# A change to a kernel

A Trainium2 kernel in raw Bass. Each change is traced through the code before it is run; then its result is given, and at the end why.

## The inputs

From the reference program:

~~~python
D_MODEL = 1024
BATCH = 1
SEQ = 256
DEPTH = 2
N_A_LAYERS = max(1, DEPTH // 2)
N_B_LAYERS = DEPTH - N_A_LAYERS
D_RNN = 1536
N_RNN_BLOCKS = 16
RNN_BLOCK = D_RNN // N_RNN_BLOCKS
CONV_WIDTH = 4
RGLRU_C = 8.0
D_FF = -(-8 * D_MODEL // (3 * 256)) * 256
N_HEADS = 16
N_KV_GROUPS = 4
HEADS_PER_GROUP = N_HEADS // N_KV_GROUPS
D_QK = 96
D_V = 64
ROPE_DIMS = D_QK // 4
ROPE_THETA = 500000.0
CMP_BLOCK = 32
CMP_STRIDE = 16
CMP_HIDDEN = 256
SEL_BLOCK = 64
SEL_TOPK = 8
WINDOW = 512
Q_BLOCK = 128
N_BRANCH = 3
EPS = 1e-6
N_MIXERS = 2
N_A = (DEPTH + 1) // N_MIXERS
N_B = DEPTH // N_MIXERS
S5_WIDTH = D_MODEL
S5_GROUP = 16
S5_GROUPS = S5_WIDTH // S5_GROUP
S5_STATE = 64
S5_CHUNK = 128
S5_DT_MIN = 1e-3
S5_DT_MAX = 1e-1
N_HEADS_2 = 8
HEAD_DIM = D_MODEL // N_HEADS_2
ATTN_WIDTH = N_HEADS_2 * HEAD_DIM
MOBA_BLOCK = 256
MOBA_TOPK = 3
ROT_DIM = HEAD_DIM // 4
D_FF_2 = 2816
MACARON_WEIGHT = 0.5
_drawn_inputs = setup_inputs
def setup_inputs(seed=0):
    out = dict(first_inputs(seed))
    for name, value in second_inputs(seed + 1).items():
        if name != "x":
            out[name + "_2"] = value
    return out
def setup_inputs(seed=0):
    import zlib
    import numpy as np
    out = dict(_drawn_inputs(seed))
    spreads = {}
    factors = {'norm_g': 3.683,
     'a_conv_b': 3.6,
     'a_b_ra': 8.0,
     'a_b_ix': 8.0,
     'kv_norm_g': 8.0,
     'cmp_pos_k': 8.0,
     'cmp_pos_v': 3.093,
     'b_gate_bias': 8.0,
     'ffn_norm_2': 3.506,
     'mix_norm_2': 5.904,
     's5_a_re_2': 8.0,
     's5_b_re_2': 2.892,
     's5_b_im_2': 2.913,
     's5_c_re_2': 2.963,
     's5_c_im_2': 2.906,
     'moba_q_norm_2': 8.0,
     'moba_k_norm_2': 8.0}
    for name, (base, spread) in spreads.items():
        noise = np.random.default_rng([zlib.crc32(name.encode()), seed]).standard_normal(out[name].shape)
        drawn = base * np.exp(spread * noise) if base else spread * noise
        out[name] = __import__('jax').numpy.asarray(drawn.astype(out[name].dtype))
    for name, factor in factors.items():
        out[name] = (out[name] * factor).astype(out[name].dtype)
    return out
~~~

## The kernel

This version passes the check below. Parts that the changes do not touch are left out, as marked.

~~~python
from contextlib import ExitStack
import numpy as np
import concourse.bass as bass
import concourse.mybir as mybir
ALU = mybir.AluOpType
ACT = mybir.ActivationFunctionType
AX = mybir.AxisListType
F32 = mybir.dt.float32
F32R = mybir.dt.float32r
I32 = mybir.dt.int32
P = 128
T = 256
D = 1024
KT = D // P
# ... lines 15 to 19 left out
GT = 3
# ... lines 21 to 42 left out
ST = 32
CH = 64
LC = T // CH
POW = LC + 1
# ... lines 47 to 60 left out
def layer_plan():
    return [
        dict(kind="rglru", gain="norm_00", scale=1.0),
        dict(kind="ffn", gain="norm_01", scale=1.0),
        dict(kind="nsa", gain="kv", scale=1.0),
        dict(kind="ffn", gain="norm_11", scale=1.0),
        dict(kind="final", gain=None, scale=1.0),
        dict(kind="ffn", gain="ffn_00", scale=0.5),
        dict(kind="s5", gain="mix_0", scale=1.0),
        dict(kind="ffn", gain="ffn_01", scale=0.5),
        dict(kind="ffn", gain="ffn_10", scale=0.5),
        dict(kind="moba", gain="mix_1", scale=1.0),
        dict(kind="ffn", gain="ffn_11", scale=0.5),
# ... lines 74 to 82 left out
def number_phases(phases):
    units, at = [], {k: 0 for k in HALF}
    hg = 0
    for n, ph in enumerate(phases):
        ph["u0"] = len(units)
        ph["norm"] = ph["hw"] = n
        ph["hg"] = hg if ph["gain"] else None
        hg += ph["gain"] is not None
        ph["next"] = phases[n + 1]["gain"] if n + 1 < len(phases) else None
        ph["next_hg"] = hg
# ... lines 93 to 97 left out
    ffns, after = [], False
    for ph in phases:
# ... lines 100 to 102 left out
        after = after or ph["kind"] == "nsa"
    ffns[0]["prep"] = ffns[1]["tables"] = True
    return units
def two_blocks(nc, ins, out, phases):
    units = number_phases(phases)
    n_halves = 2 * len(units)
    with ExitStack() as ctx:
        def sem(name):
            return ctx.enter_context(nc.semaphore(name))
# ... lines 112 to 132 left out
        hg_hi = sb("hg_hi", [P, KT, T], F32R)
        hg_lo = sb("hg_lo", [P, KT, T], F32R)
# ... lines 135 to 143 left out
        rstd = sb("rstd", [P, T])
# ... lines 145 to 160 left out
        bank = [nc.alloc_psum_tensor(f"bank{b}", [P, 512], F32) for b in range(8)]
# ... lines 162 to 186 left out
        for ph in phases:
# ... lines 188 to 333 left out
        for ph in phases:
# ... lines 335 to 339 left out
        class Attention:
# ... lines 341 to 352 left out
            def step(self, n):
# ... lines 354 to 359 left out
            def o_tile(self, group, b):
                tiles = slice(2 * group, 2 * group + 2) if self.nsa else slice(4 * group, 4 * group + 4)
                return tiles, slice(P * b, P * b + P)
# ... lines 363 to 368 left out
        for ph in phases:
# ... lines 370 to 374 left out
        s5_ident = s5_par[:, 3 * ST + CH:3 * ST + CH + P]
# ... lines 376 to 384 left out
        bp_s = [prep.sb(f"bp{i}", [P, 2, 4, LC, 32]) for i in range(2)]
# ... lines 386 to 394 left out
        u_s = s5.sb("u_s", [P, KT, T])
        over_u4 = s5.at
        u4_s = s5.sb("u4_s", [P, KT, 4, CH])
# ... lines 398 to 401 left out
        s5_late = Region(over_u4, after_ffn)
        glu = s5_late.sb("glu", [P, 2, KT, T], F32R)
        out_hi, out_lo = glu[:, 0], glu[:, 1]
        sig_s = s5_late.sb("sig_s", [P, 2, 2, T])
        s5_par_in = sem("s5_par_in")
        turn_made = sem("turn_made")
        lam_made = sem("lam_made")
        powers_made = sem("powers_made")
        pool_step = sem("pool_step")
        cb_in = [sem(f"cb_in{i}") for i in range(2)]
        cp_made = sem("cp_made")
        bp_made = sem("bp_made")
        prep_done = sem("prep_done")
        ba_kept = sem("ba_kept")
        k_made = sem("k_made")
        ba_spilled = [sem(f"ba_spilled{i}") for i in range(2)]
        ca_spilled = [sem(f"ca_spilled{i}") for i in range(2)]
        k_spilled = [sem(f"k_spilled{i}") for i in range(2)]
        turns_pool = sem("turns_pool")
        abs_made = sem("abs_made")
        table_made = sem("table_made")
        ba_in = [sem(f"ba_in{i}") for i in range(3)]
        ca_in = [sem(f"ca_in{i}") for i in range(4)]
# ... lines 425 to 435 stand in the diff
        gated = sem("gated")
        outhi_made = sem("outhi_made")
        outlo_made = sem("outlo_made")
        ba_dram = nc.dram_tensor("s5_ba", (KT, P, 2 * 4 * P), F32, kind="Internal").ap()
        ca_dram = nc.dram_tensor("s5_ca", (KT, P, 2 * 4 * P), F32, kind="Internal").ap()
        k_dram = nc.dram_tensor("s5_kernel", (KT * P, P), F32, kind="Internal").ap()
        def z_banks(r):
            return (bank[0], bank[1]) if r % 2 == 0 else (bank[2], bank[3])
        def y_bank(r):
            return bank[(7, 4)[r % 2]]
        def by_chunk(x):
            return x.rearrange("p k (c s) -> p k c s", s=LC)
        block = ctx.enter_context(nc.Block())
        @block.sync
        def _(sp):
            def load(unit, it=0, row_step=0):
                kind, row = units[unit]
                size = 2 * HALF[kind]
                if unit >= RAW:
                    sp.wait_ge(lo_made, 2 * (unit - RAW) + 2 + 2 * row_step * it)
                src = ins[kind]
                if row_step:
                    src = src[bass.ds(row + row_step * it, 1)].rearrange("a p n -> p (a n)")
                else:
                    src = src[row]
# ... lines 461 to 483 left out
        def _(pool):
# ... lines 485 to 593 left out
            def s5_weights(ph):
# ... lines 595 to 605 left out
                for kt in range(KT):
                    i = kt % 2
                    tiles = slice(4 * kt, 4 * kt + 4)
# ... lines 609 to 621 left out
                    shape = [P, 4, LC - 1, 32]
                    b_re, b_im = (bp_s[i][:, part, :, 0:1, :].broadcast_to(shape) for part in range(2))
                    w_re, w_im = (w[:, tiles, :, None].broadcast_to(shape) for w in (lp_re, lp_im))
                    out_re, out_im = bp_s[i][:, 0, :, 1:LC, :], bp_s[i][:, 1, :, 1:LC, :]
                    tmp = prep_tmp[:, :, 0:LC - 1, :]
# ... lines 627 to 635 left out
            def load_m(r):
                k_rows = k_dram.rearrange("(a c) n -> c a n", c=32)
                for row in range(LC):
                    pool.dma_start(m_slot[r % 2][32 * row:32 * row + 32, :, 32 * (LC - 1 - row):P],
                                   k_rows[:, 8 * r:8 * r + 8, 0:32 * (row + 1)]).then_inc(m_in[r % 2], 16)
# ... lines 641 to 703 left out
        def _(act):
            act.dma_start(vec[:, :], ins["vec"]).then_inc(consts_in, 16)
            act.dma_start(h[:, :, :], ins["x"]).then_inc(x_in, 16)
            def split_hi(half, it=0):
# ... lines 708 to 714 left out
                act.activation(w_hi[s][:, 0:n], raw[r][:, c * n:(c + 1) * n], ACT.Copy).then_inc(hi_made, 1)
            def make_hg_hi(gain_name, m):
                act.activation(hg_hi[:, m, :], h[:, m, :], ACT.Copy, scale=gain(gain_name, m)).then_inc(hghi_made, 1)
# ... lines 718 to 738 left out
            def ffn_phase(ph):
                half0 = 2 * ph["u0"]
                pairs0 = PAIRS * ph["f"]
                def pair(p, it=0):
# ... lines 743 to 752 left out
                    act.activation(hid_hi[:, bass.ds(p * 2 * T + 4 * T * it, 2 * T)] if p else hid_hi[:, 0:2 * T],
                                   hid_f[:, :], ACT.Copy).then_inc(hidhi_made, 1)
# ... lines 755 to 767 left out
            def keep_weights(kt):
# ... lines 769 to 775 left out
                for part in range(2):
                    act.activation(ba_sb[i][:, part, :, :], bank[5 + part][:, :].rearrange("p (q n) -> p q n", q=4), ACT.Copy)\
# ... lines 778 to 782 left out
            def rglru_phase(ph):
                half0 = 2 * ph["u0"]
                def gates(g):
# ... lines 786 to 799 left out
                    if g == 0:
                        act.activation(minus_sp8[:, :], sp4[:, :], ACT.Copy, scale=-2.0).then_inc(rexp_made, 1)
                        act.wait_ge(rexp_made, 1)
                    for q in range(GT):
                        act.activation(rec_s[:, GT * g + q, :], r[:, q, :], ACT.Exp,
                                       scale=minus_sp8[:, GT * g + q:GT * g + q + 1]).then_inc(rexp_made, 1)
                    act.wait_ge(rexp_made, GT * g + GT + 1)
                    for q in range(GT):
                        act.activation(r[:, q, :], r[:, q, :], ACT.Tanh,
                                       scale=sp4[:, GT * g + q:GT * g + q + 1]).then_inc(tanh_made, 1)
                    act.wait_ge(tanh_made, GT * g + GT)
                    act.activation(rt[:, :, :], r[:, :, :], ACT.Sqrt).then_inc(rroot_made, 1)
                def hi_of_rec(g):
# ... lines 813 to 815 left out
                    act.activation(rec_hi[:, GT * g:GT * g + GT, :], rec_f(g), ACT.Copy).then_inc(rechi_made, 1)
                for j in range(2 * RT):
# ... lines 818 to 820 left out
                    if j > RT and j % 2:
# ... lines 822 to 824 left out
                        act.activation(y, y, ACT.Gelu_apprx_tanh).then_inc(y_made, 1)
# ... lines 826 to 833 left out
            def attention(att, after_first=None):
                def exps(n):
                    job, branch, group, b, keys = att.step(n)
# ... lines 837 to 841 left out
                def keep(n):
                    job, branch, group, b, keys = att.step(n)
# ... lines 844 to 847 left out
                    for kt in range(b + 1):
                        act.activation(att.prob_t[n % 2][:, kt, :, :], bank[5 + kt][:, :].rearrange("p (i q) -> p i q", i=4),
                                       ACT.Copy).then_inc(prob_kept, 1)
                def hi_of_o(job):
# ... lines 852 to 855 left out
                    act.activation(att.o_hi[:, tiles, tokens], bank[(7, 4)[job % 2]][:, 0:width].rearrange("p (a q) -> p a q", q=P),
                                   ACT.Copy).then_inc(ohi_made, 1)
# ... lines 858 to 867 left out
            def nsa_phase(ph):
                half0 = 2 * ph["u0"]
                base = proj_n["nsa"]
                def hi_of_blocks(dst, src, made):
                    act.wait_ge(blk_made, made)
                    act.activation(dst[:, :, :], src[:, :, :], ACT.Copy).then_inc(blkhi_made, 1)
                for j in range(52):
# ... lines 875 to 878 left out
                    if 2 <= j < 10:
                        act.activation(hq_hi[:, j - 2, :], h[:, j - 2, :], ACT.Copy, scale=gain("norm_10", j - 2)).then_inc(hqhi_made, 1)
# ... lines 881 to 884 left out
                    if j == 33:
                        for side in range(2):
                            act.wait_ge(half_used, half0 + 26 + 8 * side)
                            act.activation(hid_t[:, side, :], bank[side][0:NG * NC, 0:T], ACT.Gelu_apprx_tanh).then_inc(cmp_gelu, 1)
                    if j == 44:
                        s5_lambda()
                    if j >= 34 and j < 50 and j % 2:
                        u = (j - 34) // 2
                        act.wait_ge(proj_read, base + 11 + u + 1)
                        act.activation(qr_s[0:96, 2 * u:2 * u + 2, :], q_s[0:96, 2 * u:2 * u + 2, :], ACT.Copy).then_inc(q_copied, 1)
# ... lines 895 to 898 left out
                def compressed_probs():
                    for b in range(2):
                        act.wait_ge(pc_turned, b + 1)
                        act.activation(prob_c[:, b, :, :], bank[5 + b][:, :].rearrange("p (g q) -> p g q", g=NG), ACT.Copy).then_inc(pc_kept, 1)
                attention(Attention("nsa"), compressed_probs)
                project(ph, half0 + 52, 1)
            def moba_phase(ph):
                half0 = 2 * ph["u0"]
                for j in range(24):
# ... lines 908 to 911 left out
                    if j < 16 and j % 2:
# ... lines 913 to 915 left out
                            act.wait_ge(qkms_made, u - 1)
                        act.activation(qk_sq[u % 2][:, :, :], qk_f[u % 2][:, :, :], ACT.Square).then_inc(qksq_made, 1)
                        act.activation(qk_s[:, 2 * u:2 * u + 2, :], qk_f[u % 2][:, :, :], ACT.Copy,
                                       scale=gain("q_gain" if u < 4 else "k_gain", 0)).then_inc(q_copied, 1)
                    if j == 17:
                        act.wait_ge(qkms_made, 8)
                        act.activation(qk_rms[:, :, :], bank[5][:, 0:32].rearrange("p (b n) -> p b n", b=2), ACT.Sqrt,
                                       bias=eps[:, :], scale=float(D // P)).then_inc(qkrms_made, 1)
                attention(Attention("moba"))
                project(ph, half0 + 24, 1)
            def s5_lambda():
                act.wait_ge(turn_made, 1)
                act.wait_ge(pool_const, 3)
                act.activation(s5_lim[:, :], s5_turn[:, :], ACT.Sin, scale=TWO_PI).then_inc(lam_made, 1)
                act.activation(s5_lre[:, :], s5_tmp[:, :], ACT.Sin, scale=-TWO_PI, bias=half_pi[:, :]).then_inc(lam_made, 1)
            def s5_table():
                act.wait_ge(turns_pool, 1)
                act.activation(cos_t[:, :, :], sin_t[:, :, :], ACT.Abs).then_inc(abs_made, 1)
                act.wait_ge(abs_made, 1)
                act.activation(sin_t[:, :, :], sin_t[:, :, :], ACT.Sin, scale=TWO_PI).then_inc(table_made, 1)
                act.activation(cos_t[:, :, :], cos_t[:, :, :], ACT.Sin, scale=-TWO_PI, bias=half_pi[:, :]).then_inc(table_made, 1)
                act.activation(decay[:, :, 1:CH], mag4[:, :, None].broadcast_to([P, ST, CH - 1]), ACT.Copy).then_inc(table_made, 1)
            def s5_phase(ph):
                half0 = 2 * ph["u0"]
# ... lines 940 to 969 stand in the diff
                for mp in range(4):
                    split(12 + mp, 13 + mp)
                    act.wait_ge(half_used, half0 + 13 + mp)
                    if mp >= 2:
                        act.wait_ge(gated, mp - 1)
                    for mm in range(2):
                        act.activation(sig_s[:, mp % 2, mm, :], bank[GLU_BANKS[2 * mp + mm]][:, 0:T], ACT.Sigmoid).then_inc(glu_sig, 1)
                    act.wait_ge(gated, mp + 1)
                    act.activation(out_hi[:, 2 * mp:2 * mp + 2, :], u_s[:, 2 * mp:2 * mp + 2, :], ACT.Copy).then_inc(outhi_made, 1)
                project(ph, half0 + 16, 1)
            act.wait_ge(x_in, 16)
            act.wait_ge(consts_in, 16)
            for m in range(KT):
                make_hg_hi(phases[0]["gain"], m)
                if m == 0:
                    split_hi(0)
            for half in range(1, SPLIT):
                split_hi(half)
            for ph in phases:
                if ph["kind"] == "ffn":
                    ffn_phase(ph)
                elif ph["kind"] == "final":
                    root(ph["norm"])
# ... lines 993 to 1004 left out
        def _(dve):
# ... lines 1006 to 1013 left out
            def make_hg_lo(gain_name, hg, m):
                dve.wait_ge(hghi_made, KT * hg + m + 1)
                dve.scalar_tensor_tensor(hg_lo[:, m, :], h[:, m, :], gain(gain_name, m),
                                         hg_hi[:, m, :].bitcast(F32), ALU.mult, ALU.subtract).then_inc(hg_made, 1)
            def invert(norm):
                dve.wait_ge(rms_made, norm + 1)
                dve.reciprocal(rstd[:, :], rms[:, :]).then_inc(rstd_made, 1)
                dve.wait_ge(rstd_made, norm + 1)
            halves_added = [0]
            def twice(row):
                return row[:, None, :].broadcast_to([P, 2, T])
            def two(x):
                return x.rearrange("p (a t) -> p a t", a=2)
            def add_to_h(ph, m, psum):
                dve.scalar_tensor_tensor(h[:, m, :], psum[:, T:2 * T], ph["scale"], h[:, m, :], ALU.mult, ALU.add).then_inc(h_half, 1)
                halves_added[0] += 1
                dve.wait_ge(h_half, halves_added[0])
                dve.scalar_tensor_tensor(h[:, m, :], psum[:, 0:T], ph["scale"], h[:, m, :], ALU.mult, ALU.add)\
# ... lines 1032 to 1050 left out
            def ffn_phase(ph):
                half0 = 2 * ph["u0"]
                pairs0 = PAIRS * ph["f"]
                def pair(p, it=0):
# ... lines 1055 to 1061 left out
                    dve.tensor_tensor(two(gate_s[:, :]), two(gate[:, :]), twice(rstd), ALU.mult).then_inc(gate_scaled, 1)
# ... lines 1063 to 1065 left out
                    dve.tensor_tensor(two(up_s[:, :]), two(up[:, :]), twice(rstd), ALU.mult).then_inc(up_scaled, 1)
# ... lines 1067 to 1071 left out
                    at = bass.ds(p * 2 * T + 4 * T * it, 2 * T) if p else slice(0, 2 * T)
# ... lines 1073 to 1126 left out
            def rglru_phase(ph):
# ... lines 1128 to 1166 left out
                for j in range(2 * RT):
# ... lines 1168 to 1170 left out
                    if j < RT and j % 2:
# ... lines 1172 to 1177 left out
                        dve.tensor_tensor(xb[:, m % (2 * GT):m % (2 * GT) + 2, 4:4 + T], two(bank[m // 2 % 4][:, :]), twice(rstd),
                                          ALU.mult).then_inc(xb_made, 1)
                    if j > RT and j % 2:
                        u = (j - RT) // 2
                        dve.wait_ge(half_used, half0 + j + 1)
                        dve.tensor_tensor(y_gelu[:, 2 * u:2 * u + 2, :], two(bank[j // 2 % 4][:, :]), twice(rstd), ALU.mult)\
# ... lines 1184 to 1206 left out
            def attention(att, after_first=None):
                def mask(n):
                    job, branch, group, b, keys = att.step(n)
# ... lines 1210 to 1231 left out
                def factor(n):
                    job, branch, group, b, keys = att.step(n)
# ... lines 1234 to 1264 left out
            def nsa_phase(ph):
                half0 = 2 * ph["u0"]
                base = proj_n["nsa"]
                def blocks(dst, src, rows, col, groups, pos):
                    windows = src[rows].rearrange("p g (n j) -> p g n j", j=CS)
                    n_rows = rows.stop - rows.start
                    for part in range(2):
                        dve.tensor_tensor(
                            dst[rows, CS * part:CS * part + CS, col:col + groups * NC].rearrange("p j (g n) -> p j g n", g=groups),
                            windows[:, :, part:part + NC, :].rearrange("p g n j -> p j g n"),
                            pos[rows, CS * part:CS * part + CS][:, :, None, None].broadcast_to([n_rows, CS, groups, NC]), ALU.add)\
# ... lines 1276 to 1282 left out
                for j in range(52):
# ... lines 1284 to 1291 left out
                    if j < 14 and j % 2:
                        u = j // 2
                        rows = P if u == 2 else 96
                        dve.wait_ge(half_used, half0 + j + 1)
                        dve.tensor_tensor(targets[u], two(bank[u % 4][0:rows, :]), rstd[0:rows, None, :].broadcast_to([rows, 2, T]),
# ... lines 1297 to 1304 left out
                    if j == 7:
                        dve.wait_ge(tabs_in, 32)
                        dve.wait_ge(proj_read, base + 3)
                        blocks(blk_k, kc_raw, slice(0, P), 0, NG, na_small[:, 0:CB])
                    if j == 11:
                        dve.wait_ge(blklo_made, 1)
                        own(dve.memset(blk_v[:, :, :], 0.0))
                        for e in range(2):
                            blocks(blk_v, vc_raw, slice(64 * e, 64 * e + 64), 2 * NC * e, 2, na_small[:, CB:2 * CB])
# ... lines 1314 to 1329 left out
                    if j == 38:
# ... lines 1331 to 1334 left out
                        for i in range(4):
                            rows = slice(32 * i, 32 * i + 32)
                            dve.tensor_copy(vc_s[rows, :, i, :], bank[6][rows, 0:NG * 64].rearrange("p (g v) -> p g v", g=NG))\
                               .then_inc(cmp_kept, 1)
                    if j >= 34 and j < 50 and j % 2:
                        u = (j - 34) // 2
                        dve.wait_ge(half_used, half0 + j + 1)
                        dve.scalar_tensor_tensor(q_s[0:96, 2 * u:2 * u + 2, :], two(bank[u % 4][0:96, :]), 96.0 ** -0.5,
                                                 rstd[0:96, None, :].broadcast_to([96, 2, T]), ALU.mult, ALU.mult).then_inc(proj_read, 1)
# ... lines 1344 to 1350 left out
                dve.tensor_tensor(gate_f[:, :], bank[4][0:48, 0:T], rstd[0:48, :], ALU.mult).then_inc(logits_scaled, 1)
# ... lines 1352 to 1377 left out
            def moba_phase(ph):
                half0 = 2 * ph["u0"]
                for j in range(24):
# ... lines 1381 to 1384 left out
                    if j < 16 and j % 2:
# ... lines 1386 to 1389 left out
                        dve.tensor_tensor(qk_f[u % 2][:, :, :], two(bank[u % 4][:, :]), twice(rstd), ALU.mult).then_inc(qkf_made, 1)
# ... lines 1391 to 1401 left out
                for u in range(4):
# ... lines 1403 to 1405 left out
                    dve.tensor_tensor(k, k, two(bank[u][:, :]), ALU.mult).then_inc(k_scaled, 1)
# ... lines 1407 to 1451 left out
                         dve.tensor_copy(pc_re[:, :, 0], s5_kre[:, :]),
                         dve.tensor_scalar(pc_in[:, :, 0], s5_kim[:, :], -1.0, None, ALU.mult),
                         dve.tensor_tensor(mag4[:, :], s5_mag[:, :], s5_mag[:, :], ALU.mult)])
                several([dve.tensor_tensor(mag4[:, :], mag4[:, :], mag4[:, :], ALU.mult)])
                for n in range(2):
                    several([dve.tensor_tensor(lp_re[:, :, n + 1], lp_re[:, :, n], re, ALU.mult),
                             dve.tensor_tensor(t0, lp_im[:, :, n], im, ALU.mult),
                             dve.tensor_tensor(lp_im[:, :, n + 1], lp_re[:, :, n], im, ALU.mult),
                             dve.tensor_tensor(t1, lp_im[:, :, n], re, ALU.mult)])
                    several([dve.tensor_tensor(lp_re[:, :, n + 1], lp_re[:, :, n + 1], t0, ALU.subtract),
                             dve.tensor_tensor(lp_im[:, :, n + 1], lp_im[:, :, n + 1], t1, ALU.add)])
                for n in range(POW - 1):
                    several([dve.tensor_tensor(pc_re[:, :, n + 1], pc_re[:, :, n], re, ALU.mult),
                             dve.tensor_tensor(t0, pc_in[:, :, n], im, ALU.mult),
                             dve.tensor_tensor(pc_in[:, :, n + 1], pc_in[:, :, n], re, ALU.mult),
                             dve.tensor_tensor(t1, pc_re[:, :, n], im, ALU.mult)])
                    several([dve.tensor_tensor(pc_re[:, :, n + 1], pc_re[:, :, n + 1], t0, ALU.add),
                             dve.tensor_tensor(pc_in[:, :, n + 1], pc_in[:, :, n + 1], t1, ALU.subtract)])
                dve.tensor_copy(t0, mag4[:, :]).then_inc(powers_made, 1)
            def s5_phase(ph):
                half0 = 2 * ph["u0"]
                def split(a, b):
                    for j in range(a, b):
# ... lines 1475 to 1489 stand in the diff
                    z_re, z_im = (b[:, :].rearrange("p (a c) -> p a c", a=8) for b in z_banks(r))
                    h_re, h_im = h_s[r % 2][:, 0], h_s[r % 2][:, 1]
                    def flat(x):
                        return x.rearrange("p a c -> p (a c)")
                    if r == 0:
                        dve.wait_ge(table_made, 3)
                    dve.wait_ge(ba_used, 2 * r + 2)
                    dve.tensor_tensor(t[0], z_re, cos, ALU.mult).then_inc(z_read, 1)
                    dve.tensor_tensor(t[1], z_im, sin, ALU.mult).then_inc(z_read, 1)
                    dve.tensor_tensor(t[2], z_re, sin, ALU.mult).then_inc(z_read, 1)
                    dve.tensor_tensor(t[3], z_im, cos, ALU.mult).then_inc(z_read, 1)
                    dve.wait_ge(z_read, 4 * r + 4)
                    several([dve.tensor_tensor(t[0], t[0], t[1], ALU.add),
# ... lines 1503 to 1508 stand in the diff
                    several([dve.tensor_tensor(t[0], t[0], sin, ALU.mult),
                             dve.tensor_tensor(t[3], t[3], cos, ALU.mult)])
                    if r >= 2:
                        dve.wait_ge(ca_used, 2 * r - 2)
                    dve.tensor_tensor(h_re, t[1], t[2], ALU.subtract).then_inc(h_made, 1)
                    dve.tensor_tensor(h_im, t[0], t[3], ALU.add).then_inc(h_made, 1)
                    dve.wait_ge(h_made, 2 * r + 2)
                def lo_of_g(r):
                    dve.wait_ge(ghi_made, r + 1)
                    dve.tensor_tensor(hg_lo[:, 2 * r:2 * r + 2, :], u_s[:, 2 * r:2 * r + 2, :], hg_hi[:, 2 * r:2 * r + 2, :].bitcast(F32),
                                      ALU.subtract).then_inc(glo_made, 1)
# ... lines 1520 to 1537 stand in the diff
                split(11, 12)
                for mp in range(4):
                    dve.wait_ge(glu_sig, 2 * mp + 2)
                    uu = u_s[:, 2 * mp:2 * mp + 2, :]
                    dve.tensor_tensor(uu, uu, sig_s[:, mp % 2, :, :], ALU.mult).then_inc(gated, 1)
                    split(12 + mp, 13 + mp)
                    dve.wait_ge(outhi_made, mp + 1)
                    dve.tensor_tensor(out_lo[:, 2 * mp:2 * mp + 2, :], uu, out_hi[:, 2 * mp:2 * mp + 2, :].bitcast(F32), ALU.subtract)\
                       .then_inc(outlo_made, 1)
                project(ph, half0 + 16, 1)
            dve.wait_ge(x_in, 16)
            dve.wait_ge(consts_in, 16)
            for m in range(KT):
                make_hg_lo(phases[0]["gain"], 0, m)
                if m == 0:
                    split_lo(0)
            for half in range(1, SPLIT):
                split_lo(half)
            if phase_of("rglru"):
                softplus_lambda()
            for ph in phases:
                if ph["kind"] == "ffn":
                    ffn_phase(ph)
                elif ph["kind"] == "final":
                    invert(ph["norm"])
                    for m in range(KT):
                        dve.scalar_tensor_tensor(h[:, m, :], h[:, m, :], gain("final", m), rstd[:, :],
# ... lines 1565 to 1578 left out
        def _(pe):
# ... lines 1580 to 1594 left out
            def from_hg(half, psum, it=0, hg=None, cols=P):
                hi, lo = weights(half, it)
                for k in range(KT):
                    if hg is not None:
                        pe.wait_ge(hg_made, KT * hg + k + 1)
                    last = three_passes(psum, hi[:, k * cols:(k + 1) * cols], lo[:, k * cols:(k + 1) * cols],
                                        hg_hi[:, k, :], hg_lo[:, k, :], k == 0, k == KT - 1)
                last.then_inc(half_used, 1)
# ... lines 1603 to 1616 left out
            def ffn_phase(ph):
                half0 = 2 * ph["u0"]
                pairs0 = PAIRS * ph["f"]
                def pair(p, it=0):
                    half = half0 + 4 * p
                    for side in range(2):
# ... lines 1623 to 1626 left out
                        for c in range(2):
                            from_hg(half + 2 * side + c, psum[:, c * T:(c + 1) * T], it,
                                    hg=ph["hg"] if p == 0 and side == 0 and c == 0 else None)
# ... lines 1630 to 1667 left out
            def chunk_weights(kt):
# ... lines 1669 to 1674 left out
                for part in range(2):
                    for q in range(4):
                        pe.transpose(bank[5 + part][:, P * q:P * q + P], b[:, part, q, :, :].rearrange("p s n -> p (s n)"), s5_ident)
                for part in range(2):
                    for q in range(4):
                        last = pe.matmul(bank[7][32 * q:32 * q + 32, 0:P], b[:, part, q, 0, :],
                                         c[:, part, q, 0:LC, :].rearrange("p s n -> p (s n)"), start=part == 0, stop=part == 1)
                last.then_inc(prep_done, 1)
            def rglru_phase(ph):
# ... lines 1684 to 1700 left out
                for j in range(2 * RT):
# ... lines 1702 to 1707 left out
                    from_hg(half0 + j, bank[u % 4][:, j % 2 * T:(j % 2 + 1) * T], hg=ph["hg"] if j == 0 else None)
# ... lines 1709 to 1723 left out
            def token_major(half, side, psum):
                hi, lo = weights(half)
                for b in range(2):
                    t = slice(P * b, P * b + P)
                    for q in range(KT // 2):
                        k = side * (KT // 2) + q
                        w = slice(q * T, (q + 1) * T)
                        out_ap = psum[b][:, 0:T]
                        pe.matmul(out_ap, hg_hi[:, k, t], hi[:, w], start=k == 0, stop=False)
                        pe.matmul(out_ap, hg_lo[:, k, t], hi[:, w], start=False, stop=False)
                        last = pe.matmul(out_ap, hg_hi[:, k, t], lo[:, w], start=False, stop=k == KT - 1)
                last.then_inc(half_used, 1)
            def attention(att, score, pv, step_waits, after_first):
                def scores(n):
                    job, branch, group, b, keys = att.step(n)
# ... lines 1739 to 1745 left out
                def turn(n):
                    job, branch, group, b, keys = att.step(n)
# ... lines 1748 to 1763 left out
                def kept_at(att, n):
                    return kept0[0] + sum(att.step(x)[3] + 1 for x in range(n))
# ... lines 1766 to 1779 left out
            def nsa_phase(ph):
                half0 = 2 * ph["u0"]
                base = proj_n["nsa"]
                for j in range(18):
# ... lines 1784 to 1786 left out
                    if j in (4, 5):
                        from_hg(half0 + j, bank[u % 4][:, j % 2 * T:(j % 2 + 1) * T])
                    elif j < 14:
                        from_hg(half0 + j, bank[u % 4][0:96, j % 2 * T:(j % 2 + 1) * T], hg=ph["hg"] if j == 0 else None, cols=96)
# ... lines 1791 to 1794 left out
                for j in range(18, 26):
# ... lines 1796 to 1799 left out
                    for q in range(4):
                        tok = 4 * (j - 18) + q
                        w = slice(T * q, T * q + T)
# ... lines 1803 to 1805 left out
                for j in range(26, 34):
# ... lines 1807 to 1809 left out
                    for q in range(4):
                        tok = 4 * (j - 26) + q
                        w = slice(T * q, T * q + T)
# ... lines 1813 to 1878 left out
                def step_waits(n):
                    group = att.step(n)[2]
# ... lines 1881 to 1891 left out
            def moba_phase(ph):
# ... lines 1893 to 1900 left out
                for j in range(16):
# ... lines 1902 to 1904 left out
                    from_hg(half0 + j, bank[u % 4][:, j % 2 * T:(j % 2 + 1) * T], hg=ph["hg"] if j == 0 else None)
# ... lines 1906 to 1917 left out
                        mean_of_heads(7)
                att = Attention("moba")
                pe.wait_ge(tabs_in, 16 * (2 * ("nsa" in sub_n) + 1))
                pe.wait_ge(qkrstd_made, 1)
                pe.wait_ge(proj_read, proj_n["moba"] + 8)
                for u in range(4):
                    for c in range(2):
                        for b in range(2):
                            r = qk_rstd[:, b, 8 + 2 * u + c:9 + 2 * u + c].broadcast_to([P, P])
                            last = pe.matmul(bank[u][:, T * c + P * b:T * c + P * b + P], r, att.ident, start=True, stop=True)
                    last.then_inc(krs_made, 1)
                def score(branch, hd, b):
                    return qk_s[:, hd, P * b:P * b + P], qk_s[:, 8 + hd, :]
                def pv(psum, group, b, i):
                    hd = 4 * group + i
                    job = 2 * group + b
                    for kt in range(b + 1):
                        last = pe.matmul(psum[:, P * i:P * i + P], v_s[:, kt, P * hd:P * hd + P], att.prob_t[job % 2][:, kt, i, :],
                                         start=kt == 0, stop=kt == b)
                    return last
                attention(att, score, pv, lambda n: pe.wait_ge(k_scaled, 4), None)
                project(ph, half0 + 24, 1, 8, mo_o,
                        lambda k: pe.wait_ge(o_made, job_n["moba"] + 2 * (k // 4) + 2))
# ... lines 1941 to 1947 stand in the diff
                        pe.wait_ge(ba_in[kt % 3], 16 * (kt // 3 + 1))
                        for q in range(4):
                            at = slice(CH * (4 * (kt % 2) + q), CH * (4 * (kt % 2) + q) + CH)
                            for part in range(2):
# ... lines 1952 to 1962 stand in the diff
                            a = 4 * (kt % 2) + q
                            pe.matmul(y_bank(r)[:, CH * a:CH * a + CH], m_slot[r % 2][:, a, :], u4_s[:, kt, q, :], start=True, stop=False)
                            for part in range(2):
                                last = pe.matmul(y_bank(r)[:, CH * a + 1:CH * a + CH], ca_slot[kt % 4][:, part, q, :],
                                                 h_s[r % 2][:, part, a, 0:CH - 1], start=False, stop=part == 1)
                        last.then_inc(ca_used, 1)
                def gate_products(i, columns):
                    side, mp = divmod(i, 4)
                    hi, lo = weights(half0 + 8 + i)
                    for mm in columns:
                        m = 2 * mp + mm
                        if side == 0 and mm == columns[0]:
# ... lines 1975 to 1981 stand in the diff
                                pe.wait_ge(glo_made, k // 2 + 1)
                            w = slice((2 * kk + mm) * P, (2 * kk + mm + 1) * P)
                            last = three_passes(bank[GLU_BANKS[m]][:, 0:T], hi[:, w], lo[:, w], hg_hi[:, k, :], hg_lo[:, k, :],
# ... lines 1985 to 2011 stand in the diff
                pe.wait_ge(glu_sig, 8)
                project(ph, half0 + 16, 1, 8, glu,
                        lambda k: pe.wait_ge(outlo_made, k // 2 + 1))
            for ph in phases:
                if ph["kind"] == "ffn":
                    ffn_phase(ph)
                elif ph["kind"] == "final":
                    mean_square(ph["norm"])
                elif ph["kind"] == "rglru":
                    rglru_phase(ph)
                elif ph["kind"] == "nsa":
                    nsa_phase(ph)
                elif ph["kind"] == "moba":
                    moba_phase(ph)
                elif ph["kind"] == "s5":
                    s5_phase(ph)
def units_8(w):
    n = w.shape[1]
    return w.reshape(KT, P, n // 256, 2, P).transpose(2, 1, 3, 0, 4).reshape(n // 256, P, 2 * KT * P)
def units_k(w):
    kt = w.shape[0] // P
    return w.reshape(kt, P, D // P, P).transpose(2, 1, 0, 3).reshape(D // P, P, kt * P)
def units_cols(w, cols):
# ... lines 2035 to 2056 left out
def rotary_table(rows, half):
# ... lines 2058 to 2060 left out
    out = np.zeros((rows, 2 * T), np.float32)
# ... lines 2062 to 2075 left out
def rows_padded(a, rows=P):
    return np.concatenate([a, np.zeros((rows - a.shape[0],) + a.shape[1:], a.dtype)])
# ... lines 2078 to 2083 left out
def lay_out(i):
    gk, gv = NG * 96, NG * 64
    kv = i["kv_w"]
    k_cmp, v_cmp, k_sel, v_sel, k_win, v_win = np.split(kv, np.cumsum([gk, gv, gk, gv, gk]), axis=1)
# ... lines 2088 to 2137 left out
    starts = LC * np.arange(CH, dtype=np.float32)
# ... lines 2139 to 2158 left out
~~~

## The check

Each version is built for the chip and then run in the instruction-level simulator with its race detector on. The run must end, and the outputs must be finite and agree with the reference within bounds. A version can fail by a data race, a semaphore race, a deadlock, NaN or inf, wrong values, a read of memory that it has not written, or a refusal by the build. The simulator fills memory that was never written with NaN and refuses most reads of bytes that still belong to an earlier tile.

## Change 1, to the kernel above

~~~diff
--- before.py
+++ after.py
@@ -425,11 +425,15 @@
         m_in = [sem(f"m_in{i}") for i in range(2)]
         ba_used = sem("ba_used")
         ca_used = sem("ca_used")
+        u_made = sem("u_made")
         u4_made = sem("u4_made")
         z_read = sem("z_read")
         z_scanned = sem("z_scanned")
         h_made = sem("h_made")
+        u4_turned = sem("u4_turned")
         g_made = sem("g_made")
+        g_turned = sem("g_turned")
+        g_kept = sem("g_kept")
         ghi_made = sem("ghi_made")
         glo_made = sem("glo_made")
         glu_sig = sem("glu_sig")
@@ -940,30 +944,42 @@
                 def split(a, b):
                     for j in range(a, b):
                         split_hi(half0 + j + SPLIT)
+                def keep_chunk_rows(r):
+                    act.wait_ge(u4_turned, r + 1)
+                    act.activation(u4_s[:, 2 * r:2 * r + 2, :, :], y_bank(r)[:, :].rearrange("p (k q c) -> p k q c", k=2, q=4), ACT.Copy)\
+                       .then_inc(u4_made, 1)
                 def gelu(r):
                     act.wait_ge(ca_used, 2 * r + 2)
-                    y = y_bank(r)[:, :].rearrange("p (k q c) -> p k q c", k=2, q=4)
-                    for q in range(4):
-                        for step in range(LC):
-                            act.activation(by_chunk(u_s[32 * q:32 * q + 32, 2 * r:2 * r + 2, :])[:, :, :, step],
-                                           y[32 * step:32 * step + 32, :, q, :], ACT.Gelu_apprx_tanh).then_inc(g_made, 1)
+                    act.activation(u4_s[:, 2 * r:2 * r + 2, :, :], y_bank(r)[:, :].rearrange("p (k q c) -> p k q c", k=2, q=4),
+                                   ACT.Gelu_apprx_tanh).then_inc(g_made, 1)
                 def hi_of_g(r):
                     if r == 0:
                         act.wait_ge(half_used, half0 + 8)
-                    act.wait_ge(g_made, 16 * (r + 1))
-                    act.activation(hg_hi[:, 2 * r:2 * r + 2, :], u_s[:, 2 * r:2 * r + 2, :], ACT.Copy).then_inc(ghi_made, 1)
+                    act.wait_ge(g_turned, r + 1)
+                    g = u_s[:, 2 * r:2 * r + 2, :]
+                    act.activation(g, two(y_bank(r)[:, :]), ACT.Copy).then_inc(g_kept, 1)
+                    act.wait_ge(g_kept, r + 1)
+                    act.activation(hg_hi[:, 2 * r:2 * r + 2, :], g, ACT.Copy).then_inc(ghi_made, 1)
+                def two(x):
+                    return x.rearrange("p (a t) -> p a t", a=2)
                 split(0, 2)
                 root(ph["norm"])
-                split(2, 4)
-                split(4, 6)
-                split(6, 8)
+                split(2, 3)
+                keep_chunk_rows(0)
+                split(3, 5)
+                keep_chunk_rows(1)
+                split(5, 7)
+                keep_chunk_rows(2)
+                split(7, 8)
                 gelu(0)
+                keep_chunk_rows(3)
                 hi_of_g(0)
                 gelu(1)
                 hi_of_g(1)
                 gelu(2)
+                split(8, 9)
                 hi_of_g(2)
-                split(8, 11)
+                split(9, 11)
                 gelu(3)
                 hi_of_g(3)
                 split(11, 12)
@@ -1475,15 +1491,8 @@
                         split_lo(half0 + j + SPLIT)
                 def keep_u(r):
                     dve.wait_ge(half_used, half0 + 2 * r + 2)
-                    u = by_chunk(two(bank[5 + r % 2][:, :]))
-                    scale = by_chunk(twice(rstd))
-                    for q in range(4):
-                        rows = slice(32 * q, 32 * q + 32)
-                        for step in range(LC):
-                            row = LC - 1 - step
-                            dve.tensor_tensor(u4_s[32 * row:32 * row + 32, 2 * r:2 * r + 2, q, :], u[rows, :, :, step],
-                                              scale[rows, :, :, step], ALU.mult).then_inc(u4_made, 1)
-                def states(r):
+                    dve.tensor_tensor(u_s[:, 2 * r:2 * r + 2, :], two(bank[5 + r % 2][:, :]), twice(rstd), ALU.mult).then_inc(u_made, 1)
+                def states(r, between=None):
                     tiles = slice(8 * r, 8 * r + 8)
                     cos, sin, keep = cos_t[:, tiles, :], sin_t[:, tiles, :], decay[:, tiles, :]
                     t = [x[:, :, :] for x in rot]
@@ -1503,6 +1512,8 @@
                              dve.tensor_tensor(t[3], t[3], t[2], ALU.subtract)])
                     dve.tensor_tensor_scan(flat(t[0]), flat(keep), flat(t[0]), 0.0, ALU.mult, ALU.add).then_inc(z_scanned, 1)
                     dve.tensor_tensor_scan(flat(t[3]), flat(keep), flat(t[3]), 0.0, ALU.mult, ALU.add).then_inc(z_scanned, 1)
+                    if between:
+                        between()
                     dve.wait_ge(z_scanned, 2 * r + 2)
                     several([dve.tensor_tensor(t[1], t[0], cos, ALU.mult),
                              dve.tensor_tensor(t[2], t[3], sin, ALU.mult)])
@@ -1520,18 +1531,17 @@
                 split(0, 2)
                 invert(ph["norm"])
                 keep_u(0)
-                split(2, 4)
+                split(2, 3)
                 keep_u(1)
+                split(3, 4)
                 states(0)
-                split(4, 6)
                 keep_u(2)
                 states(1)
-                split(6, 8)
                 keep_u(3)
                 states(2)
                 lo_of_g(0)
-                lo_of_g(1)
-                states(3)
+                split(4, 8)
+                states(3, lambda: lo_of_g(1))
                 lo_of_g(2)
                 split(8, 11)
                 lo_of_g(3)
@@ -1941,7 +1951,7 @@
             def s5_phase(ph):
                 half0 = 2 * ph["u0"]
                 def chunk_inputs(r):
-                    pe.wait_ge(u4_made, 16 * (r + 1))
+                    pe.wait_ge(u4_made, r + 1)
                     if r >= 2:
                         pe.wait_ge(z_read, 4 * (r - 1))
                     for kt in (2 * r, 2 * r + 1):
@@ -1952,11 +1962,34 @@
                                 last = pe.matmul(z_banks(r)[part][:, at], ba_slot[kt % 3][:, part, q, :], u4_s[:, kt, q, :],
                                                  start=True, stop=True)
                         last.then_inc(ba_used, 1)
+                def rows_of(q):
+                    return s5_ident[:, 32 * q:32 * q + 32]
+                def turn_inputs(r):
+                    pe.wait_ge(u_made, r + 1)
+                    if r >= 2:
+                        pe.wait_ge(u4_made, r - 1)
+                    out = y_bank(r)[:, :].rearrange("p (k q c) -> p k q c", k=2, q=4)
+                    for q in range(4):
+                        for step in range(LC):
+                            row = LC - 1 - step
+                            last = pe.matmul(out[32 * row:32 * row + 32, :, q, :], rows_of(q),
+                                             by_chunk(u_s[:, 2 * r:2 * r + 2, :])[:, :, :, step], start=True, stop=True)
+                    last.then_inc(u4_turned, 1)
+                def turn_outputs(r):
+                    pe.wait_ge(g_made, r + 1)
+                    out = y_bank(r)[:, :].rearrange("p (k c s) -> p k c s", k=2, s=LC)
+                    for step in range(LC):
+                        for q in range(4):
+                            last = pe.matmul(out[32 * q:32 * q + 32, :, :, step], rows_of(step), u4_s[:, 2 * r:2 * r + 2, q, :],
+                                             start=True, stop=True)
+                    last.then_inc(g_turned, 1)
                 def chunk_outputs(r):
                     pe.wait_ge(m_in[r % 2], 16 * LC * (r // 2 + 1))
                     pe.wait_ge(h_made, 2 * r + 2)
                     if r >= 2:
-                        pe.wait_ge(g_made, 16 * (r - 1))
+                        pe.wait_ge(g_kept, r - 1)
+                    else:
+                        pe.wait_ge(u4_made, r + 3)
                     for kt in (2 * r, 2 * r + 1):
                         pe.wait_ge(ca_in[kt % 4], 16 * (kt // 4 + 1))
                         for q in range(4):
@@ -1975,7 +2008,7 @@
                             if mp < 3:
                                 pe.wait_ge(z_read, 12 if mp == 0 else 16)
                             else:
-                                pe.wait_ge(g_made, 48 if m == 6 else 64)
+                                pe.wait_ge(g_kept, 3 if m == 6 else 4)
                         for kk in range(4):
                             k = 4 * side + kk
                             if mp == 0 and mm == 0 and kk % 2 == 0:
@@ -1985,27 +2018,39 @@
                                                 k == 0, k == KT - 1)
                     if columns[-1] == 1:
                         last.then_inc(half_used, 1)
-                def u_unit(u):
-                    for c in range(2):
-                        if c == 0 and u >= 2:
-                            pe.wait_ge(u4_made, 16 * (u - 1))
-                        from_hg(half0 + 2 * u + c, bank[5 + u % 2][:, c * T:(c + 1) * T], hg=ph["hg"] if u == 0 and c == 0 else None)
-                u_unit(0)
+                def u_half(u, c):
+                    if c == 0 and u >= 2:
+                        pe.wait_ge(u_made, u - 1)
+                    from_hg(half0 + 2 * u + c, bank[5 + u % 2][:, c * T:(c + 1) * T], hg=ph["hg"] if u == 0 and c == 0 else None)
+                u_half(0, 0)
+                u_half(0, 1)
                 mean_square(ph["norm"])
-                u_unit(1)
+                u_half(1, 0)
+                turn_inputs(0)
+                u_half(1, 1)
                 chunk_inputs(0)
-                u_unit(2)
+                u_half(2, 0)
+                turn_inputs(1)
+                u_half(2, 1)
                 chunk_inputs(1)
-                u_unit(3)
+                u_half(3, 0)
+                turn_inputs(2)
+                u_half(3, 1)
                 chunk_outputs(0)
                 chunk_inputs(2)
+                turn_inputs(3)
+                turn_outputs(0)
                 chunk_outputs(1)
                 chunk_inputs(3)
+                turn_outputs(1)
                 chunk_outputs(2)
-                for i in range(3):
-                    gate_products(i, (0, 1))
+                gate_products(0, (0, 1))
+                turn_outputs(2)
+                gate_products(1, (0, 1))
+                gate_products(2, (0, 1))
                 gate_products(3, (0,))
                 chunk_outputs(3)
+                turn_outputs(3)
                 gate_products(3, (1,))
                 for i in range(4, 8):
                     gate_products(i, (0, 1))
~~~

### Trace

1. The hunks in order.
- Semaphores: adds u_made, u4_turned, g_turned, g_kept.
- ACT: keep_chunk_rows copies y_bank(r) into u4_s. gelu writes u4_s once. hi_of_g copies y_bank(r) into u_s, then into hg_hi. The splits are reordered.
- DVE keep_u: one write into u_s, counted on u_made. states takes `between`.
- DVE: lo_of_g(1) moves between the scans of states(3) and their wait.
- DVE order: split(4, 8) moves after lo_of_g(0).
- PE chunk_inputs: waits `u4_made, r + 1`.
- PE turn_inputs and turn_outputs: identity matmuls into y_bank(r); chunk_outputs gets new waits.
- PE gate_products: the g_made wait becomes g_kept.
- PE u_half and the new order.

2. Operands and layout. `rows_of(q)` is [128, 32] and fp32. The moving operand is [128, 2, 64]; each output starts at partition 0, 32, 64 or 96, as in chunk_weights. turn_inputs gives out[32*row + j, k, q, c] = u[32q + j, k, 4c + step] with row = 3 − step, the mapping of the old keep_u. turn_outputs gives out[32q + j, k, c, step] = gelu(y)[32*step + j, k, q, c], the mapping of the old gelu. Every matmul there is `start=True, stop=True`. The Trainium skill, "PSUM — Partial Sum Buffer", states that such a start clears written-bits and not data, so the 16 single writes keep their values and fill the bank. The same page speaks of stepped outputs as setting bits only on the addressed columns, so the step-4 output is legal though slow. s5_ident was read by PE earlier in chunk_weights; its load is left out.

3. Banks 7 and 4, with r = 0, 2 on bank 7 and r = 1, 3 on bank 4. Can a PE write meet an ACT read?
- turn_inputs(2) waits `u4_made` ≥ 1, and turn_inputs(3) waits ≥ 2: keep_chunk_rows(0) and (1) have finished.
- chunk_outputs(0) waits `u4_made` ≥ 3 and chunk_outputs(1) waits ≥ 4: keep_chunk_rows(2) and (3) have finished.
- turn_outputs(r) waits `g_made` ≥ r + 1, after the gelu read.
- chunk_outputs(2) and (3) wait `g_kept` ≥ 1 and 2; columns 6 and 7 wait 3 and 4.
- gelu(r) waits `ca_used` ≥ 2r + 2; hi_of_g(r) waits `g_turned` ≥ r + 1.

Each of these hand-overs has its own line. One question stays open: turn_inputs(0) follows mean_square, whose bank is left out. It waits `u_made` ≥ 1, and keep_u(0) follows invert, which waits rms_made from root. Any mean-square bank is therefore read first. Earlier users of banks 7 and 4 are tied in through the hg_made wait in u_half(0, 0).

4. Banks 5 and 6. u_half(2, 0) waits `u_made` ≥ 1 and u_half(3, 0) waits ≥ 2, so keep_u has read the bank that is overwritten. That replaces the removed u4_made wait exactly.

5. SBUF. u4_s tiles 2r, 2r+1 are written by keep_chunk_rows(r), read by chunk_inputs(r) after `u4_made` ≥ r + 1, read again by chunk_outputs(r), and overwritten by gelu(r) after `ca_used` ≥ 2r + 2. "PSUM — Partial Sum Buffer" states that matmuls start and complete in program order, so ca_used covers all those reads. u_s is read by turn_inputs(r) and overwritten in hi_of_g(r) after g_turned, later on PE. The ACT read of g follows `act.wait_ge(g_kept, r + 1)`. lo_of_g waits ghi_made. glu, over u4_s, is first written after `gated`, which follows glu_sig and all gate products; these come after turn_outputs(3) on PE. hg_hi is overwritten only after `half_used, half0 + 8`.

6. Counts. Each new semaphore has one incrementing engine and four increments, and the plan has one s5 phase. The waits reach at most 4. Four more semaphores is small growth against the 256 on the core, of which some are reserved; the total is left out.

7. Does the new order close a cycle outside the weight stream?
- keep_u(1) needs half0 + 4, after turn_inputs(0), which needs only keep_u(0).
- states(0) needs chunk_inputs(0), which needs keep_chunk_rows(0).
- turn_inputs(1) needs keep_u(1), issued before states(0).
- chunk_inputs(1) needs keep_chunk_rows(1); keep_u(2) needs u_half(2, 1); turn_inputs(2) needs keep_u(2).
- chunk_outputs(0) needs keep_chunk_rows(2) and states(0).
- chunk_inputs(2) needs z_read ≥ 4. turn_inputs(3) needs keep_u(3), after states(1), which needs chunk_inputs(1).
- ACT gelu(0) precedes keep_chunk_rows(3); neither chunk_outputs(0) nor turn_inputs(3) waits on ACT beyond keep_chunk_rows(2).
- turn_outputs(0), chunk_outputs(1), chunk_inputs(3), turn_outputs(1), chunk_outputs(2) each find their producer issued earlier.

These waits form no cycle.

8. The weight stream. split(j) prepares half half0 + j + SPLIT. DVE now holds split(4, 8) until after keep_u(2) (half0 + 6), keep_u(3) (half0 + 8), states(2) and lo_of_g(0). The u halves up to half0 + 7 then need lo from j ≤ 3, which holds if SPLIT ≥ 4. In the passing code keep_u(3) came after split(6, 8), so it bounds nothing of that kind. It does have gate_products(3, (0,)), half0 + 11, before chunk_outputs(3), while ACT's split(8, 11) follows hi_of_g(2), and DVE's split(8, 11) follows lo_of_g(2); that leaves SPLIT ≥ 1 possible. In its tail, ACT split(11, 12) follows hi_of_g(3), which follows gate_products(3, (0,)), so half0 + 11 comes from j ≤ 10. The value of SPLIT is left out.

9. The raw slots. `sp.wait_ge(lo_made, 2 * (unit - RAW) + 2 ...)` holds each load until lo of the unit RAW earlier is made. ACT's split(5, 7) and split(7, 8) precede keep_chunk_rows(2) and gelu(0), and so precede DVE's split(4, 8), which waits through lo_of_g(0) on hi_of_g(0). ACT's j = 7 needs its raw unit, which needs lo up to half j = 7 − 2·RAW or one above. DVE has made j ≤ 3 by then, so RAW ≥ 2 with even SPLIT suffices, and RAW ≥ 3 in any case. RAW and the waits in split_hi are left out. If split_hi also waits for the slot by half_used, j = 6 before keep_chunk_rows(2) would need about half0 + 7, and PE reaches half0 + 8 without keep_chunk_rows(2). j = 2 before keep_chunk_rows(0) needs about half0 + 3, met by u_half(1, 0). j = 4 needs half0 + 5, met by u_half(2, 0). j = 7 needs half0 + 8. The new split(8, 9) after gelu(2) needs half0 + 9, met by gate_products(0), which needs glo_made ≥ 2; lo_of_g(1) inside states(3) supplies it. The placements fit a ring of SPLIT halves at each point.

10. `between`. lo_of_g(1) waits ghi_made ≥ 2, from hi_of_g(1) after turn_outputs(1), which does not depend on states(3). It touches hg_lo, u_s and hg_hi, none of the rot tiles, and the `z_scanned` wait remains after it.

11. Weighing. The printed lines show no unordered access, no miscount and no cycle, and the layouts match the old ones. The remaining exposure is a deadlock through the unprinted SPLIT and RAW, or a refusal of the stepped PSUM output. The riskiest new access is chunk_outputs(1) writing bank 4 after keep_chunk_rows(3) reads it, closed by `pe.wait_ge(u4_made, r + 3)`. The forecast is a pass.

Verdict before the run: it passes the check (chance of passing: 72 in 100).

### Result

The version passed the check. It also gave the right result on a Trainium2 chip.

## Why change 1 passed

A near version failed with a data race:

~~~text
PsumBankConflict: PSUM bank conflict (core 0): DVE READ(bank7) and the earlier Activation READ(bank7) both use PSUM bank 7, partitions 0-31, and nothing orders them: the earlier instruction is Activation instruction #652 and engine DVE is only synchronized with Activation instructions through #651.
Prior Instruction I-3423 : ACT Activation out=[dt.float32@u_s_182_set:[[2048, 128], [1, 512]]] in=[dt.float32@bank7_set:[[512, 128], [1, 512]], 0, 1, 0] func=ActivationFunctionType.Copy  update:S[g_kept]++1
[cut]
~~~

From that version to this one:

~~~diff
--- before.py
+++ after.py
@@ -957,7 +957,8 @@
                         act.wait_ge(half_used, half0 + 8)
                     act.wait_ge(g_turned, r + 1)
-                    g = two(y_bank(r)[:, :])
+                    g = u_s[:, 2 * r:2 * r + 2, :]
+                    act.activation(g, two(y_bank(r)[:, :]), ACT.Copy).then_inc(g_kept, 1)
+                    act.wait_ge(g_kept, r + 1)
                     act.activation(hg_hi[:, 2 * r:2 * r + 2, :], g, ACT.Copy).then_inc(ghi_made, 1)
-                    act.activation(u_s[:, 2 * r:2 * r + 2, :], g, ACT.Copy).then_inc(g_kept, 1)
                 def two(x):
                     return x.rearrange("p (a t) -> p a t", a=2)
@@ -1526,5 +1527,5 @@
                 def lo_of_g(r):
                     dve.wait_ge(ghi_made, r + 1)
-                    dve.tensor_tensor(hg_lo[:, 2 * r:2 * r + 2, :], two(y_bank(r)[:, :]), hg_hi[:, 2 * r:2 * r + 2, :].bitcast(F32),
+                    dve.tensor_tensor(hg_lo[:, 2 * r:2 * r + 2, :], u_s[:, 2 * r:2 * r + 2, :], hg_hi[:, 2 * r:2 * r + 2, :].bitcast(F32),
                                       ALU.subtract).then_inc(glo_made, 1)
                 split(0, 2)
@@ -1988,5 +1989,4 @@
                     if r >= 2:
                         pe.wait_ge(g_kept, r - 1)
-                        pe.wait_ge(glo_made, r - 1)
                     else:
                         pe.wait_ge(u4_made, r + 3)
@@ -2010,5 +2010,4 @@
                             else:
                                 pe.wait_ge(g_kept, 3 if m == 6 else 4)
-                                pe.wait_ge(glo_made, 3 if m == 6 else 4)
                         for kk in range(4):
                             k = 4 * side + kk
~~~

The tightest place is the round trip through `y_bank(r)`, banks 7 and 4, which now carry turned inputs, chunk outputs and turned outputs in sequence. The rule comes from the Trainium skill, "PSUM — Partial Sum Buffer": two engines on one bank and quadrant at once collide, read against read included.

In this version ACT is the only reader of the turned outputs. `act.activation(g, two(y_bank(r)[:, :]), ACT.Copy).then_inc(g_kept, 1)` copies the bank into `u_s`, `act.wait_ge(g_kept, r + 1)` orders the following read of `g`, and `lo_of_g` reads `u_s` in SBUF after `ghi_made`. PE reuses the bank behind `pe.wait_ge(g_kept, r - 1)` and `pe.wait_ge(g_kept, 3 if m == 6 else 4)`.

In the near version, ACT read the bank twice, first into `hg_hi` with `ghi_made`, then into `u_s` with `g_kept`. `lo_of_g` read `two(y_bank(r)[:, :])` on DVE after `dve.wait_ge(ghi_made, r + 1)` alone. That wait covers the first copy and not the second. The message says the same: DVE is synchronized through #651, and the unordered read is #652, I-3423, with output `u_s_182_set`, input `bank7_set` and update `g_kept`. The DVE read is the one in `lo_of_g`, at r = 0 or r = 2, where `y_bank(r)` is bank 7; the printed part of the message does not show which. Message and skill page agree.

The trace in hindsight. One clause of step 5 is false: the first write of `glu` does not follow all gate products, and `gate_products` 0 to 2 and `gate_products(3, (0,))` are issued before `turn_outputs(3)`. That write follows `act.wait_ge(half_used, half0 + 13 + mp)` at mp = 0, met by `gate_products(4, (0, 1))`, which does come after `turn_outputs(3)`, so the conclusion stands. Steps 3 and 5 decided it: they paired hand-overs of banks 7 and 4 with their waits, and noted `act.wait_ge(g_kept, r + 1)` and the `ghi_made` wait before `lo_of_g`. They did not state that keeping DVE off `y_bank(r)` is what avoids a read-against-read conflict. Steps 8 and 9 rested on left-out lines (SPLIT, RAW, the waits in `split_hi`), and step 9 guessed a slot wait on `half_used`. Steps 2 and 3 leaned on the unprinted load of `s5_ident` and the bank of `mean_square`. The result settles the open doubts: no deadlock in the weight stream, and the stepped PSUM output builds and gave the right result on the chip.

To carry over. When a change routes data back through a PSUM bank, list every reader of that bank by engine. Where ScalarE and VectorE both read it, check that the second engine's wait covers the first engine's last read of the bank, not only an earlier one.
